# A change to a kernel

A Trainium2 kernel in Tile for eight cores. Each change is traced through the code before it is run; then its result is given, and at the end why.

## The inputs

From the reference program:

~~~python
D_MODEL = 1024
BATCH = 1
SEQ = 1024
DEPTH = 1
N_META = 16
BLOCK = 128
WINDOW = 128
N_PAD = BLOCK - N_META
ROPE_THETA = 10000.0
SWA_HEADS = 8
SWA_KV_HEADS = 2
SWA_HEAD_DIM = 64
MLA_HEADS = 4
MLA_Q_RANK = 256
MLA_KV_RANK = 256
MLA_NOPE_DIM = 128
MLA_ROPE_DIM = 64
MLA_V_DIM = 128
SWA_Q_COLS = SWA_HEADS * SWA_HEAD_DIM
SWA_KV_COLS = SWA_KV_HEADS * SWA_HEAD_DIM
MLA_OUT_COLS = MLA_HEADS * MLA_V_DIM
D_MIX = SWA_Q_COLS + MLA_OUT_COLS
IN_SPLITS = (SWA_Q_COLS, SWA_Q_COLS + SWA_KV_COLS, SWA_Q_COLS + 2 * SWA_KV_COLS,
             SWA_Q_COLS + 2 * SWA_KV_COLS + MLA_Q_RANK,
             SWA_Q_COLS + 2 * SWA_KV_COLS + MLA_Q_RANK + MLA_KV_RANK)
IN_COLS = SWA_Q_COLS + 2 * SWA_KV_COLS + MLA_Q_RANK + MLA_KV_RANK + MLA_ROPE_DIM
N_GROUPS = 4
EXPERTS_PER_GROUP = 8
N_EXPERTS = N_GROUPS * EXPERTS_PER_GROUP
TOP_K = 2
D_EXPERT = 256
LN_EPS = 1e-5
RMS_EPS = 1e-6
ALPHA = (2.0 * DEPTH) ** 0.25
BETA = (8.0 * DEPTH) ** -0.25
NEG = -1e30
~~~

The reference program's inputs, by name, type and shape, before any split over the cores:

~~~text
x: bfloat16 [1, 1024, 1024]
meta_tokens: bfloat16 [16, 1024]
ln_in_g: bfloat16 [1024]
ln_in_b: bfloat16 [1024]
w_in: bfloat16 [1, 1024, 1344]
swa_sinks: bfloat16 [1, 8]
mla_q_norm_g: bfloat16 [1, 256]
mla_w_uq: bfloat16 [1, 256, 768]
mla_kv_norm_g: bfloat16 [1, 256]
mla_w_ukv: bfloat16 [1, 256, 1024]
swa_out_norm_g: bfloat16 [1, 512]
mla_out_norm_g: bfloat16 [1, 512]
w_o: bfloat16 [1, 1024, 1024]
ln1_g: bfloat16 [1, 1024]
ln1_b: bfloat16 [1, 1024]
moe_w_group: bfloat16 [1, 1024, 4]
moe_b_group: bfloat16 [1, 4]
moe_w_router: bfloat16 [1, 1024, 32]
moe_b_router: bfloat16 [1, 32]
moe_w_gate: bfloat16 [1, 32, 1024, 256]
moe_w_up: bfloat16 [1, 32, 1024, 256]
moe_w_down: bfloat16 [1, 32, 256, 1024]
ln2_g: bfloat16 [1, 1024]
ln2_b: bfloat16 [1, 1024]
~~~

## The kernel

This version passes the check below. Parts that the changes do not touch are left out, as marked.

~~~python
import math
import numpy as np
import ml_dtypes
from contextlib import ExitStack
from concourse import mybir
import concourse.bass as bass
from concourse.libnrt import CoreAddress, get_dma_mask_from_physical
from concourse.replica_groups import logical_to_physical_core_id
BF = mybir.dt.bfloat16
F32 = mybir.dt.float32
U32 = mybir.dt.uint32
OP = mybir.AluOpType
AF = mybir.ActivationFunctionType
AX = mybir.AxisListType
G = [list(range(8))]
C8 = ("core_a", "core_b", "hbm")
ALPHA = 2.0 ** 0.25
LN_EPS = 1e-5
RMS_EPS = 1e-6
NEG = -1e30
CAP = 128
NROW = 8 * CAP
NK = NROW // 128
NT = 5
ACT_ONEHOT = (3,)
def input_shard_spec():
    return {
        "x": (None, C8, None),
        "moe_w_gate": (None, C8, None, None),
        "moe_w_up": (None, C8, None, None),
        "moe_w_down": (None, C8, None, None),
    }
# ... lines 33 to 36 left out
    def cs(pos):
        a = pos.astype(np.float32)[:, None] * inv[None, :]
        return np.cos(a).astype(np.float32), np.sin(a).astype(np.float32)
    cm, sm = cs(np.arange(16))
# ... lines 41 to 73 left out
    perm = np.zeros((128, 128))
# ... lines 75 to 84 left out
    cf = np.zeros((128, NROW), np.float32)
# ... lines 86 to 88 left out
def send_to(arm, home, src=None):
    node = arm.node_id_4 if arm is not None else 0
    to = logical_to_physical_core_id(home, node)
    me = int(arm) % 128 if arm is not None else logical_to_physical_core_id(src, node)
    return CoreAddress.from_physical(to), get_dma_mask_from_physical(me, to)
def kernel(tc, ins, outs):
    nc = tc.nc
    V, S, P, T, SY = nc.vector, nc.scalar, nc.gpsimd, nc.tensor, nc.sync
# ... lines 97 to 101 left out
    t_cf = nc.inline_tensor(cf_np, name="t_cf")
    pid = nc.partition_id()
    es = ExitStack()
    with es:
        p1 = es.enter_context(tc.tile_pool(name="p1", bufs=1))
        p3 = es.enter_context(tc.tile_pool(name="p3", bufs=2))
        p2 = es.enter_context(tc.tile_pool(name="p2", bufs=2))
        psb = es.enter_context(tc.tile_pool(name="psb", bufs=2, space=bass.MemoryType.PSUM))
        pss = es.enter_context(tc.tile_pool(name="pss", bufs=4, space=bass.MemoryType.PSUM))
        dp = es.enter_context(tc.tile_pool(name="dp", bufs=1, space=bass.MemoryType.DRAM))
        shared = {"w_in": "A", "XO": "A", "w_o": "F", "wx": "F", "PP": "A", "fin": "A",
                  "hT": "J", "QT": "J", "Psw": "G", "PswT": "H", "lnm_xh": "H",
                  "x_sb": "I", "xn1": "I", "wukT": "N", "h1T": "N", "QT2": "N", "agb": "B2", "go": "B2", "meta_kv": "B3", "nec": "B3", "lnx_h": "E", "cf": "E",  "olT": "O", "Qn": "O", "w_uv": "U", "q0": "U", "w_uq": "G", "cqT": "Z", "obb": "Z", "qas": "Z2", "ob_oT": "Z2",
                  "rowb": "Y", "yrec": "Y", "qaz": "K", "ob": "K", "meta_sb": "L", "qnT": "L", "qlT": "M", "e32": "M"}
        def t(shape, dt, name):
            if name in shared:
                return p1.tile(shape, dt, name=name, tag=shared[name])
            if name in ("h1p", "t1", "h2p", "t2", "lnx_xh", "hres2", "xr"):
                return p3.tile(shape, dt, name=name, tag="w4")
            return p1.tile(shape, dt, name=name)
        def big():
            return psb.tile([128, 1024], F32, tag="big", name="big")
        def sm():
            return pss.tile([128, 512], F32, tag="sm", name="sm")
        def smb():
            return pss.tile([128, 1024], BF, tag="sm", name="smb")
        ET = mybir.EngineType
        with tc.manual_schedule(engines={ET.PE, ET.DVE, ET.Activation, ET.Pool, ET.SP}):
# ... lines 130 to 137 left out
            voff = {}
            def row(n):
                return ins[n][:] if len(ins[n].shape) == 1 else ins[n][0]
            def vec_load(dst, rows, base):
                o = 0
                for n, k in rows:
                    S.dma_start(dst[o:o + k, :], row(n).rearrange("(k p) -> k p", p=128))
                    voff[n] = base + o
                    o += k
# ... lines 147 to 161 left out
            smask = t([128, 256], BF, "smask")
            SY.dma_start(smask[:], t_smask[bass.ds(pid, 1)].rearrange("o p c -> (o p) c"))
            mask = t([128, 1024], BF, "mask")
            SY.dma_start(mask[:], t_mask[bass.ds(pid, 1)].rearrange("o p c -> (o p) c"))
            def rows_bc(dst, n):
                SY.dma_start(dst, row(n).unsqueeze(0).to_broadcast([128, dst.shape[1]]))
            sb = t([128, 44], BF, "sb")
            rows_bc(sb[:, 36:44], "swa_sinks")
            rows_bc(sb[:, 0:4], "moe_b_group")
            rows_bc(sb[:, 4:36], "moe_b_router")
            sinkb, rbias = sb[:, 36:44], sb[:, 0:36]
            rowb = t([1, 6 * 1024], BF, "rowb")
            for k, n in enumerate(["ln_in_g", "ln_in_b", "ln1_g", "ln1_b", "ln2_g", "ln2_b"]):
                SY.dma_start(rowb[0:1, k * 1024:(k + 1) * 1024], row(n).unsqueeze(0))
            ident = cb[:, 0:128]
            perm = cb[:, 128:256]
            identf_t = t([128, 128], F32, "identf")
            identf = identf_t[:]
# ... lines 180 to 183 left out
            cosN, sinN = pt[:, 0:32], pt[:, 32:64]
            cosM, sinM = pt[0:16, 64:96], pt[0:16, 96:128]
            cosT, sinT = pt[:, 128:272], pt[:, 272:416]
            eloc = pt[:, 416:420]
# ... lines 188 to 206 left out
            vT = t([128, 28], F32, "vT")
            def vec_T(src, n, b):
                vps = smb()
                T.transpose(vps[:, 0:n], src[:], ident[0:n, 0:n])
                V.tensor_copy(vT[:, b:b + n], vps[:, 0:n])
            def vcol(n, k):
                return vT[:, voff[n] + k:voff[n] + k + 1]
            def rsqrt(out, in_ap, mul, eps, n, w=1):
                tmp = p2.tile([128, 8], F32, tag="rs_tmp", name="rs_tmp")
                V.tensor_scalar(tmp[0:n, 0:w], in_ap, mul, eps, OP.mult, OP.add)
                P.tensor_tensor(out, tmp[0:n, 0:w], mhalf[0:n, 0:w], OP.pow)
            def ln_stats(src, n, nm, st=None):
                if st is None:
                    st = t([128, 2, 6], F32, nm + "_st")
                    for k in range(2):
                        V.bn_stats(st[0:n, k], src[0:n, k * 512:(k + 1) * 512])
                mv = t([128, 2], F32, nm + "_mv")
                V.bn_aggr(mv[0:n], st[0:n])
                r = t([128, 1], F32, nm + "_r")
                rsqrt(r[0:n], mv[0:n, 1:2], 1.0, LN_EPS, n)
                return mv, r
            hT = t([128, 2, 8, 144], BF, "hT")
            XC, MC = slice(0, 128), slice(128, 144)
            def ln_scale(src, n, nm, mv, r):
                xh = t([n, 1024], F32, nm + "_xh")
                for i in range(2):
                    V.tensor_scalar(xh[:, i * 512:(i + 1) * 512], src[:, i * 512:(i + 1) * 512], mv[0:n, 0:1], r[0:n],
                                    OP.subtract, OP.mult)
                return xh
            def ln_transpose(xh, n, nm):
                hf = t([128, 8, n], F32, nm + "_h")
                o_ = 0 if n == 128 else 128
                pss_ = []
                for i in range(2):
                    ps = sm()
                    pss_.append(ps)
                    for k in range(4):
                        T.transpose(ps[:, k * n:(k + 1) * n], xh[:, (4 * i + k) * 128:(4 * i + k + 1) * 128],
                                    identf[0:n, 0:n])
                for k in range(4):
                    V.tensor_scalar(hf[:, k], pss_[0][:, k * n:(k + 1) * n], vcol("ln_in_g", k), vcol("ln_in_b", k), OP.mult, OP.add)
                    S.activation(hf[:, 4 + k], pss_[1][:, k * n:(k + 1) * n], AF.Identity, bias=vcol("ln_in_b", 4 + k),
                                 scale=vcol("ln_in_g", 4 + k))
                V.tensor_copy(hT[:, 0, 0:4, o_:o_ + n], hf[:, 0:4])
                S.copy(hT[:, 0, 4:8, o_:o_ + n], hf[:, 4:8])
                for hs in (slice(0, 4), slice(4, 8)):
                    V.tensor_tensor(hT[:, 1, hs, o_:o_ + n], hf[:, hs], hT[:, 0, hs, o_:o_ + n], OP.subtract)
            def nat(ps, cols, n, lo, w, split=2, part=None):
                last = split * 8 - 1
                for i in range(split * 8):
                    if part is None or i // 8 == part:
                        T.matmul(ps[0:n, 0:w], hT[:, i // 8, i % 8, cols], w_in[:, i % 8, lo:lo + w], start=(i == 0), stop=(i == last))
                return ps
            def rope_nat(src, n, H, c_, s_, tag):
                ta = p2.tile([128, H, 2, 32], F32, tag="wa", name=tag + "a")
                tb = p2.tile([128, H, 2, 32], F32, tag="wb", name=tag + "b")
                sv = src.rearrange("p (h t c) -> p h t c", t=2, c=32)
                cb_ = c_.unsqueeze(1).unsqueeze(1).to_broadcast([n, H, 2, 32])
                sb_ = s_.unsqueeze(1).to_broadcast([n, H, 32])
                V.tensor_tensor(ta[0:n], sv, cb_, OP.mult)
                V.scalar_tensor_tensor(tb[0:n, :, 0], sv[:, :, 1], -1.0, sb_, OP.mult, OP.mult)
                V.tensor_tensor(tb[0:n, :, 1], sv[:, :, 0], sb_, OP.mult)
                return ta, tb
# ... lines 270 to 272 left out
            def ssq_of(ps, n, w, tag):
                junk = p2.tile([128, 512], BF, tag="sg", name="junk")
                ssq = t([128, 1], F32, tag + "_ssq")
                S.activation(junk[0:n, 0:w], ps, AF.Square, accum_out=ssq[0:n])
                rr = t([128, 1], F32, tag + "_rr")
                rsqrt(rr[0:n], ssq[0:n], 1.0 / w, RMS_EPS, n)
                return rr
            def kv_chain(ps, n, c_, s_, dst_nat, tag):
                rr = ssq_of(ps[0:n, 0:256], n, 256, tag)
                ta, tb = rope_nat(ps[0:n, 256:320], n, 1, c_, s_, "kr")
                krd = p2.tile([128, 2, 64], BF, tag="krd", name="krd")
                V.tensor_tensor(krd[0:n], ta[0:n].rearrange("p h t c -> p h (t c)").to_broadcast([n, 2, 64]),
                                tb[0:n].rearrange("p h t c -> p h (t c)").to_broadcast([n, 2, 64]), OP.add)
                V.tensor_scalar(dst_nat, ps[0:n, 0:256], rr[0:n], None, OP.mult)
                tp = smb()
                w = n
                T.transpose(tp[:, 2 * w:3 * w], krd[0:n].rearrange("p a b -> p (a b)"), ident[0:n, 0:n])
                T.transpose(tp[:, 0:w], dst_nat[:, 0:128], ident[0:n, 0:n])
                T.transpose(tp[:, w:2 * w], dst_nat[:, 128:256], ident[0:n, 0:n])
                return tp
            mvx, rx = ln_stats(x_sb, 128, "lnx")
            V.tensor_copy(identf_t[:], ident)
            vec_T(vecA, 16, 0)
            xh = ln_scale(x_sb, 128, "lnx", mvx, rx)
            ln_transpose(xh, 128, "lnx")
            kvp = nat(sm(), XC, 128, 1024, 320)
            mvm, rm = ln_stats(meta_sb, 16, "lnm")
            mh = ln_scale(meta_sb, 16, "lnm", mvm, rm)
            vps_ = nat(sm(), XC, 128, 640, 128, 1)
            tpx = kv_chain(kvp, 128, cosN, sinN, agb[:, 0:256], "kvx")
            V.tensor_copy(agb[:, 256:640], tpx[:, 0:384])
            every = t([128, 8, 640], BF, "every")
            with tc.collective(replica_groups=G, shared_outs=[every[:]], sems=1) as cc:
                (rs,) = cc.sems
                cc.remote_dma_broadcast_einops(every[:], agb[:], remote_sem=rs, repeat="R p f -> S p R f")
                cc.wait_inc(rs, 16, acquire=[every[:]])
            ag2 = t([128, 256], BF, "ag2")
            S.copy(ag2[:, 128:256], vps_[:, 0:128])
            ln_transpose(mh, 16, "lnm")
            kps = sm()
            for k in range(8):
                T.matmul(kps[:, 0:144], w_in[:, k, 512:640], hT[:, 0, k, :], start=(k == 0), stop=(k == 7))
            kar = t([128, 144], BF, "kar")
            S.copy(kar[:], kps[:, 0:144])
            cq = nat(sm(), XC, 128, 768, 256, 2, 0)
            pr = sm()
            T.matmul(pr[:, 0:144], perm, kar[:], start=True, stop=True)
            ka1 = t([128, 144], F32, "ka1")
            ka2 = t([128, 144], F32, "ka2")
            kaT = t([128, 144], BF, "kaT")
            V.tensor_tensor(ka1[:], kar[:], cosT, OP.mult)
            V.tensor_tensor(ka2[:], pr[:, 0:144], sinT, OP.mult)
            V.tensor_tensor(ag2[:, 0:128], ka1[:, 0:128], ka2[:, 0:128], OP.add)
            V.tensor_tensor(every2[:, 0, 0:16], ka1[:, 128:144], ka2[:, 128:144], OP.add)
            with tc.collective(replica_groups=G, shared_outs=[every2[:, 1:9]], sems=1) as cc:
                (rs,) = cc.sems
                cc.remote_dma_broadcast_einops(every2[:, 1:9], ag2[:], remote_sem=rs, repeat="R p f -> S p R f")
                cc.wait_inc(rs, 16, acquire=[every2[:, 1:9]])
            nat(cq, XC, 128, 768, 256, 2, 1)
            rq = ssq_of(cq[:, 0:256], 128, 256, "cq")
            mkv = nat(sm(), MC, 16, 1024, 320)
            vec_T(vecB, 12, 16)
            gkv = voff["mla_kv_norm_g"]
            gkvs = t([128, 2], F32, "gkvs")
            SC = 192 ** -0.5
            V.tensor_scalar(gkvs[:], vT[:, gkv:gkv + 2], SC, None, OP.mult)
            wukT = t([128, 4, 2, 128], BF, "wukT")
            wtp = smb()
            for h in range(4):
                for k in range(2):
                    j = h * 2 + k
                    T.transpose(wtp[:, j * 128:(j + 1) * 128], w_ukv[:, k, h * 256:h * 256 + 128], ident)
            S.copy(wukT[:].rearrange("p h k c -> p (h k c)"), wtp[:])
            cqn = p2.tile([128, 256], F32, tag="sg", name="cqn")
            V.tensor_scalar(cqn[:], cq[:, 0:256], rq[:], None, OP.mult)
            qps = nat(sm(), XC, 128, 0, 512, 1)
            tp = sm()
            for k in range(2):
                T.transpose(tp[:, k * 128:(k + 1) * 128], cqn[:, k * 128:(k + 1) * 128], identf)
            cqT = t([128, 2, 2, 128], BF, "cqT")
            cqf = p2.tile([128, 2, 128], F32, tag="sg", name="cqf")
            for k in range(2):
                V.tensor_scalar(cqf[:, k], tp[:, k * 128:(k + 1) * 128], vcol("mla_q_norm_g", k), None, OP.mult)
            V.tensor_copy(cqT[:, 0], cqf[:])
            V.tensor_tensor(cqT[:, 1], cqf[:], cqT[:, 0], OP.subtract)
            w_o = t([128, 8, 1024], BF, "w_o")
            wg = t([128, 4, 8, 256], BF, "wg")
            wu = t([128, 4, 8, 256], BF, "wu")
            wd = t([128, 4, 2, 1024], BF, "wd")
            V.tensor_copy(w_o[0:1, 0, 0:1], every2[0:1, 1, 0:1])
            SY.dma_start(w_o[:], ins["w_o"][0].rearrange("(k p) c -> p k c", p=128))
            w_r = t([128, 8, 36], BF, "w_r")
            SY.dma_start(w_r[:, :, 0:4], ins["moe_w_group"][0].rearrange("(k p) c -> p k c", p=128))
            SY.dma_start(w_r[:, :, 4:36], ins["moe_w_router"][0].rearrange("(k p) c -> p k c", p=128))
            def w_load(e):
                SY.dma_start(wg[:, e], ins["moe_w_gate"][0, e].rearrange("(k p) c -> p k c", p=128))
                SY.dma_start(wu[:, e], ins["moe_w_up"][0, e].rearrange("(k p) c -> p k c", p=128))
                SY.dma_start(wd[:, e], ins["moe_w_down"][0, e].rearrange("(k p) c -> p k c", p=128))
            w_load(0)
            w_load(1)
            ypack = dp.tile([2 * NROW, 1024], BF, name="ypack")
            SY.dma_start(ypack[:].rearrange("(z p) f -> p z f", p=128), zt[:].unsqueeze(1).to_broadcast([128, 2 * NK, 1024]))
            w_load(2)
            w_load(3)
            cf = t([128, NROW], F32, "cf")
            SY.dma_start(cf[:], t_cf[:])
            iotaR = cf[:]
            qn = sm()
            for h in range(4):
                for i in range(4):
                    T.matmul(qn[:, h * 128:(h + 1) * 128], w_uq[:, i % 2, h * 192:h * 192 + 128], cqT[:, i // 2, i % 2], start=(i == 0), stop=(i == 3))
            qr = sm()
            for i in range(4):
                T.matmul(qr[:, 0:256], cqT[:, i // 2, i % 2], w_uq[:, i % 2].rearrange("p (h c) -> p h c", c=192)[:, :, 128:192],
                         start=(i == 0), stop=(i == 3))
            tpm = kv_chain(mkv, 16, cosM, sinM, meta_kv[:], "kvm")
            V.tensor_copy(meta_kvT[:], tpm[:, 0:48])
            bc = t([128, 6144], BF, "bc")
            P.partition_broadcast(bc[:], rowb[:])
            gin, bin_, g1, b1, g2, b2 = [bc[:, k * 1024:(k + 1) * 1024] for k in range(6)]
            hA = xh
            for i in range(2):
                cs_ = slice(i * 512, (i + 1) * 512)
                P.tensor_tensor(hA[:, cs_], xh[:, cs_], gin[:, cs_], OP.mult)
                P.tensor_tensor(hA[:, cs_], hA[:, cs_], bin_[:, cs_], OP.add)
                P.tensor_scalar(hA[:, cs_], hA[:, cs_], ALPHA, None, OP.mult)
            for c, d in ((0, 0), (1, 1), (2, 4)):
                P.tensor_copy(rkb[:, :, :, d], vconst[:, :, c:c + 1].to_broadcast([128, 8, NT]))
            tile_thr = t([128, 7], F32, "tile_thr")
            P.tensor_scalar(tile_thr[:], iota128[:, 1:8], 128.0, 0.5, OP.mult, OP.add)
            ta, tb = rope_nat(qps[:], 128, 8, cosA, sinA, "qa")
            qas = t([128, 4, 2, 64], BF, "qas")
            V.tensor_tensor(qas[:].rearrange("p m a c -> p a m c"), ta[:].rearrange("p (a m) t c -> p a m (t c)", a=2),
                            tb[:].rearrange("p (a m) t c -> p a m (t c)", a=2), OP.add)
            qnT = t([128, 2, 4, 128], BF, "qnT")
            S.copy(qnT[:, 0].rearrange("p h q -> p (h q)"), qn[:])
            V.tensor_tensor(qnT[:, 1].rearrange("p h q -> p (h q)"), qn[:], qnT[:, 0].rearrange("p h q -> p (h q)"), OP.subtract)
            tp = smb()
            for m in range(4):
                T.transpose(tp[:, m * 128:(m + 1) * 128], qas[:, m].rearrange("p a c -> p (a c)"), ident)
            vpm = nat(sm(), MC, 16, 640, 128, 1)
            S.copy(every2[0:16, 0, 128:256], vpm[0:16, 0:128])
            qlT = t([128, 2, 4, 128], BF, "qlT")
            qls = [sm(), sm()]
            for k in range(2):
                for h in range(4):
                    for i in range(2):
                        T.matmul(qls[k][:, h * 128:(h + 1) * 128], wukT[:, h, k], qnT[:, i, h], start=(i == 0), stop=(i == 1))
            ta, tb = rope_nat(qr[:, 0:256], 128, 4, cosQ, sinQ, "qr")
            qrs = t([128, 256], BF, "qrs")
            V.tensor_tensor(qrs[:], tb[:].rearrange("p h t c -> p (h t c)"), ta[:].rearrange("p h t c -> p (h t c)"), OP.add)
            V.tensor_copy(qaz[0:64, 0].rearrange("p m q -> p (m q)"), tp[0:64, 0:512])
            S.copy(qaz[64:128, 1].rearrange("p m q -> p (m q)"), tp[64:128, 0:512])
            tp = smb()
            for k in range(2):
                T.transpose(tp[:, k * 128:(k + 1) * 128], qrs[:, k * 128:(k + 1) * 128], ident)
            V.tensor_scalar(qlT[:, 0].rearrange("p h q -> p (h q)"), qls[0][:], gkvs[:, 0:1], None, OP.mult)
            S.activation(qlT[:, 1].rearrange("p h q -> p (h q)"), qls[1][:], AF.Copy, scale=gkvs[:, 1:2])
            for a in range(2):
                b = slice(64 * a, 64 * a + 64)
                V.tensor_copy(qrT[b].rearrange("p (m a) q -> p m a q", a=2)[:, :, a],
                              tp[b, 0:256].rearrange("p (m q) -> p m q", m=2))
            mps = sm()
            for h in range(4):
                o_ = mps[:, h * 16:(h + 1) * 16]
                T.matmul(o_, qlT[:, 0, h], meta_kvT[:, 0], start=True, stop=False)
                T.matmul(o_, qlT[:, 1, h], meta_kvT[:, 1], start=False, stop=False)
                T.matmul(o_, qrT[:, h], meta_kvT[:, 2], start=False, stop=True)
            msc = t([128, 4, 16], F32, "msc")
            V.tensor_copy(msc[:].rearrange("p h k -> p (h k)"), mps[:, 0:64])
            mmax = t([128, 4], F32, "mmax")
            V.tensor_reduce(mmax[:], msc[:], axis=AX.X, op=OP.max)
            pkv = t([128, 256], BF, "pkv")
            V.tensor_copy(pkv[:], every2[:, bass.ds(pid, 1)].rearrange("p o c -> p (o c)"))
            smax = t([128, 8], F32, "smax")
            nsm = t([128, 8], F32, "nsm")
            ssum = t([128, 8], F32, "ssum")
            Psw = t([128, 8, 256], BF, "Psw")
            PswT = t([128, 8, 2, 128], BF, "PswT")
            HS = [slice(0, 4), slice(4, 8)]
            def swa_scores(gq):
                sps = big()
                sv = sps[:].rearrange("p (h k) -> p h k", k=256)
                for m in range(4):
                    T.matmul(sv[:, m], ident, smask[:], start=True, stop=False, skip_group_check=True)
                    T.matmul(sv[:, m, 128:256], qaz[:, gq, m], ag2[:, 0:128], start=False, stop=False, skip_group_check=True)
                    T.matmul(sv[:, m, 0:128], qaz[:, gq, m], pkv[:, 0:128], start=False, stop=True, skip_group_check=True)
                return sv
            def swa_soft(gq, sv):
                hs = HS[gq]
                V.tensor_reduce(smax[:, hs], sv, axis=AX.X, op=OP.max)
                V.tensor_tensor(smax[:, hs], smax[:, hs], sinkb[:, hs], OP.max)
                V.tensor_scalar(nsm[:, hs], smax[:, hs], -1.0, None, OP.mult)
                for m in range(4):
                    h = 4 * gq + m
                    S.activation(Psw[:, h], sv[:, m], AF.Exp, bias=nsm[:, h:h + 1], accum_out=ssum[:, h:h + 1])
            def swa_pT(gq):
                tp = smb()
                for m in range(4):
                    h = 4 * gq + m
                    for b in range(2):
                        j = m * 2 + b
                        T.transpose(tp[:, j * 128:(j + 1) * 128], Psw[:, h, b * 128:(b + 1) * 128], ident)
                V.tensor_copy(PswT[:, HS[gq]].rearrange("p h b q -> p (h b q)"), tp[:])
            def swa_pv(gq):
                for m in range(4):
                    h = 4 * gq + m
                    T.matmul(oa[:, h * 64:(h + 1) * 64], PswT[:, h, 0], pkv[:, 128 + 64 * gq:192 + 64 * gq], start=True, stop=False)
                    T.matmul(oa[:, h * 64:(h + 1) * 64], PswT[:, h, 1], ag2[:, 128 + 64 * gq:192 + 64 * gq], start=False, stop=True)
# ... lines 482 to 485 left out
            PP = t([128, 4 * 1040 + 4 * 9 * 128], BF, "PP")
            Pm = PP[:, 0:4160].rearrange("p (h k) -> p h k", h=4)
            PmT = PP[:, 4160:].rearrange("p (h j q) -> p h j q", h=4, j=9)
            olT = t([128, 4, 2, 128], BF, "olT")
            def m_scores(h):
                sp = big()
                for n in range(2):
                    o_ = sp[:, n * 512:(n + 1) * 512]
                    js = slice(4 * n, 4 * n + 4)
                    T.matmul(o_, ident, mask[:, n * 512:(n + 1) * 512], start=True, stop=False)
                    T.matmul(o_, qlT[:, 0, h], ev[:, js, 256:384], start=False, stop=False)
                    T.matmul(o_, qlT[:, 1, h], ev[:, js, 384:512], start=False, stop=False)
                    T.matmul(o_, qrT[:, h], ev[:, js, 512:640], start=False, stop=True)
                return sp
            def m_max(h, sp):
                V.tensor_reduce(mx[:, h:h + 1], sp[:], axis=AX.X, op=OP.max)
                V.tensor_scalar(nmx[:, h:h + 1], mx[:, h:h + 1], mmax[:, h:h + 1], -1.0, OP.max, OP.mult)
                S.activation(Pm[:, h, 0:1024], sp[:], AF.Exp, bias=nmx[:, h:h + 1], accum_out=msum[:, h, 0:1])
                S.activation(Pm[:, h, 1024:1040], msc[:, h], AF.Exp, bias=nmx[:, h:h + 1], accum_out=msum[:, h, 1:2])
            def m_pT(h):
                tp = smb()
                for j in range(8):
                    T.transpose(tp[:, j * 128:(j + 1) * 128], Pm[:, h, j * 128:(j + 1) * 128], ident)
                tpm_ = smb()
                T.transpose(tpm_[0:16, 0:128], Pm[:, h, 1024:1040], ident)
                V.tensor_copy(PmT[:, h, 0:8].rearrange("p j q -> p (j q)"), tp[:])
                V.tensor_copy(PmT[0:16, h, 8], tpm_[0:16, 0:128])
            def m_pv(h):
                olp = sm()
                for c in range(2):
                    o_ = olp[:, c * 128:(c + 1) * 128]
                    for j in range(8):
                        T.matmul(o_, ev[:, j, c * 128:(c + 1) * 128], PmT[:, h, j], start=(j == 0), stop=False)
                    T.matmul(o_, meta_kv[:, c * 128:(c + 1) * 128], PmT[0:16, h, 8], start=False, stop=True)
                return olp
# ... lines 521 to 525 left out
            def ob_out(h, olp):
                V.tensor_copy(olT[:, h].rearrange("p c q -> p (c q)"), olp[:, 0:256])
                V.tensor_tensor(ms1[:, h:h + 1], msum[:, h, 0:1], msum[:, h, 1:2], OP.add)
                V.reciprocal(mrec[:, h:h + 1], ms1[:, h:h + 1])
            def ob_mm(h):
                obp = sm()
                for c in range(2):
                    T.matmul(obp[:, 0:128], olT[:, h, c], w_uv[:, c, h], start=(c == 0), stop=(c == 1))
                V.tensor_scalar(obb[:, h], obp[:, 0:128], mrec[:, h:h + 1], None, OP.mult)
                junk = p2.tile([128, 512], BF, tag="sg", name="junk")
                S.activation(junk[:, 0:128], obb[:, h], AF.Square, accum_out=ssb[:, h:h + 1])
            def ob_T(h):
                tp = smb()
                T.transpose(tp[:, 0:128], obb[:, h], ident)
                V.tensor_scalar(obT[:, h], tp[:, 0:128], vT[:, 24 + h:25 + h], None, OP.mult)
            def o_mm(ps, oT, k, k0, start, stop):
                for n in range(2):
                    T.matmul(ps[n], oT[:, k], w_o[:, k0 + k, H2[n]], start=start, stop=stop)
            w_uv = t([128, 2, 4, 128], BF, "w_uv")
            for c in range(2):
                V.tensor_scalar(w_uv[:, c], w_ukv[:, c].rearrange("p (h c) -> p h c", c=256)[:, :, 128:256],
                                vT[:, gkv + c:gkv + c + 1], None, OP.mult)
            H2 = [slice(0, 512), slice(512, 1024)]
            m_max(0, m_scores(0))
            m_max(1, m_scores(1))
            m_pT(0)
            swa_soft(0, swa_scores(0))
            olp = m_pv(0)
            ob_out(0, olp)
            m_pT(1)
            swa_soft(1, swa_scores(1))
            sk = t([128, 8], F32, "sk")
            V.tensor_tensor(sk[:], sinkb, smax[:], OP.subtract)
            S.activation(sk[:], sk[:], AF.Exp)
            olp = m_pv(1)
# ... lines 561 to 625 left out
            for i in range(2):
                V.scalar_tensor_tensor(xn1[:, H2[i]], t1[:, H2[i]], r1[:], b1[:, H2[i]], OP.mult, OP.add)
            def transposed(dst, src, act_only=False):
                for i in range(2):
                    tp = smb()
                    for k in range(4):
                        kk = 4 * i + k
                        T.transpose(tp[:, k * 128:(k + 1) * 128], src[:, kk * 128:(kk + 1) * 128], ident)
                    d = dst[:, 4 * i:4 * i + 4].rearrange("p k q -> p (k q)")
                    if i and not act_only:
                        V.tensor_copy(d, tp[:, 0:512])
                    else:
                        S.copy(d, tp[:, 0:512])
            hall = dp.tile([1024, 1024], BF, name="hall")
# ... lines 640 to 669 left out
            cc.remote_dma_broadcast_einops(hall[512:1024], xn1[64:128], remote_sem=cc.sems[2], repeat="R p f -> S (R p) f")
            cc.wait_inc(cc.sems[1], 16, acquire=[route[:]])
            cc.wait_inc(cc.sems[0], 16, acquire=[hall[0:512]])
            cc.wait_inc(cc.sems[2], 16, acquire=[hall[512:1024]])
            ccx.__exit__(None, None, None)
            ngm = t([128, 1], F32, "ngm")
# ... lines 676 to 708 left out
            M = t([128, 8, 4], BF, "Mx")
# ... lines 710 to 728 left out
            XO = t([128, NT * 2048], BF, "XO")
# ... lines 730 to 734 left out
            def onehot(e):
                pos = posm[:, :, e] if e < 4 else posx[:]
                if e in ACT_ONEHOT:
                    for r in range(8):
                        S.activation(Oh[:, e, r], iota1b, AF.Abs, bias=pos[:, r:r + 1], scale=-1.0)
                    S.activation(Oh[:, e], Oh[:, e], AF.Relu, bias=1.0, scale=-1.0)
                else:
                    V.tensor_tensor(
                        Oh[:, e], iota1b.unsqueeze(1).to_broadcast([128, 8, 128]),
                        pos.unsqueeze(2).to_broadcast([128, 8, 128]), OP.is_equal)
            def warm(n):
                dm = sm()
                for _ in range(n):
                    T.matmul(dm[:, 0:128], ident, ident, start=True, stop=True, skip_group_check=True)
            def lists(e, lp):
                for r in range(8):
                    T.matmul(lp[:, e * 5:e * 5 + 5], Oh[:, e, r], rkb[:, r, e], start=(r == 0), stop=(r == 7))
            def gather(e, lp):
                with nc.allow_low_precision("row numbers"):
                    V.tensor_reduce(idxg[:, e:e + 1], lp[:, e * 5:e * 5 + 2], axis=AX.X, op=OP.add)
                P.indirect_dma_start(out=xg[:, e], out_offset=None, in_=hall[:],
                                     in_offset=bass.IndirectOffsetOnAxis(ap=idxg[:, e:e + 1], axis=0))
            def slot_rows(es_, lp):
                ee = slice(es_[0], es_[-1] + 1, es_[1] - es_[0] if len(es_) > 1 else 1)
                V.tensor_copy(li[:, ee], lp[:, 0:25].rearrange("p (e c) -> p e c", c=5)[:, ee])
            def slot_ends(ee=slice(0, NT)):
                rw = p2.tile([128, 3, NT], F32, tag="rw", name="rw")
                V.scalar_tensor_tensor(rw[:, 0, ee], li[:, ee, 4], float(CAP), li[:, ee, 2], OP.mult, OP.add)
                V.tensor_scalar(rw[:, 1, ee], li[:, ee, 3], -8192.0, 8192.0, OP.mult, OP.add)
                V.tensor_scalar(rw[:, 2, ee], li[:, ee, 2], CAP - 0.5, float(NROW - CAP), OP.is_gt, OP.mult)
                V.tensor_tensor(rw[:, 0, ee], rw[:, 0, ee], rw[:, 1, ee], OP.add)
                V.tensor_tensor(idxs[:, ee], rw[:, 0, ee], rw[:, 2, ee], OP.add)
            def exp_front(e):
                xT = p2.tile([128, 8, 128], BF, tag="wa", name="xT")
                transposed(xT, xg[:, e], act_only=e == 0)
                return xT
            def exp_gu_mm(e, xT):
                gu = big()
                gp, up = gu[:, 0:256], gu[:, 256:512]
                for w, ps in ((wg[:, e] if e < 4 else wxg, gp), (wu[:, e] if e < 4 else wxu, up)):
                    for f in range(2):
                        for k in range(8):
                            T.matmul(ps[:, f * 128:(f + 1) * 128], w[:, k, f * 128:(f + 1) * 128], xT[:, k],
                                     start=(k == 0), stop=(k == 7))
                return gp, up
            def exp_act(gu):
                gp, up = gu
                sg = p2.tile([128, 256], F32, tag="sg", name="sg")
                S.activation(sg[:], gp[:, 0:256], AF.Silu)
                hid = p2.tile([128, 2, 128], BF, tag="hid", name="hid")
                V.tensor_tensor(hid[:].rearrange("p f q -> p (f q)"), up[:, 0:256], sg[:], OP.mult)
                return hid
            def exp_down(e, hid):
                ed = wd[:, e] if e < 4 else wxd
                ysb = p2.tile([128, 1024], BF, tag="wb", name="ysb")
                yps = [sm(), sm()]
                for n in range(2):
                    for f in range(2):
                        T.matmul(yps[n][:], hid[:, f], ed[:, f, H2[n]], start=(f == 0), stop=(f == 1))
                V.tensor_copy(ysb[:, H2[0]], yps[0][:])
                S.copy(ysb[:, H2[1]], yps[1][:])
                P.indirect_dma_start(out=ypack[:], out_offset=bass.IndirectOffsetOnAxis(ap=idxs[:, e:e + 1], axis=0),
                                     in_=ysb[:], in_offset=None, bounds_check=2 * NROW - 1, oob_is_err=False)
            def extra_ranks():
                V.tensor_tensor(jr4[:], rkb[:, :, 0:4, 2], exoh[:].unsqueeze(1).to_broadcast([128, 8, 4]), OP.mult)
                with nc.allow_low_precision("ranks are small integers"):
                    V.tensor_reduce(rkb[:, :, 4, 2], jr4[:], axis=AX.X, op=OP.add)
            def extra_pos(off):
                V.tensor_tensor(jx[:], posm[:], exoh[:].unsqueeze(1).to_broadcast([128, 8, 4]), OP.mult)
                V.tensor_reduce(posx[:], jx[:], axis=AX.X, op=OP.add)
                V.tensor_scalar(posx[:], posx[:], off, None, OP.add)
            def wx_load(ex):
                exr = nc.sync.value_load(ex, min_val=0, max_val=3)
                for dst, n in ((wxg, "moe_w_gate"), (wxu, "moe_w_up"), (wxd, "moe_w_down")):
                    SY.dma_start(dst, ins[n][0, bass.ds(exr, 1)].rearrange("o (k p) c -> p (o k) c", p=128))
# ... lines 810 to 912 left out
            QT = t([128, NK, 128], BF, "QT")
            def q_T():
                tp = smb()
                for k in range(NK):
                    T.transpose(tp[:, k * 128:(k + 1) * 128], Qn[:, k * 128:(k + 1) * 128], ident)
                return tp
            fl = nc.values_load(flags[0:1, 1:2], min_val=0, max_val=127)
            exp_down(4, hid)
            yrec = t([128, 2, NK, 512], BF, "yrec")
            def returned(part, cc):
                for n in range(2):
                    cc.remote_dma_broadcast_einops(yrec[:, n], ypack[part * NROW:(part + 1) * NROW, H2[n]], remote_sem=cc.sems[n],
                                                   rearrange="R (S p) f -> S p R f")
                for n in range(2):
                    cc.wait_inc(cc.sems[n], 16, acquire=[yrec[:, n]])
            V.tensor_tensor(Qn[:], Qn[:], q0[:], OP.add)
            tq = q_T()
# ... lines 930 to 997 left out
            with tc.collective(replica_groups=G, shared_outs=[fin[:]], sems=2) as cc:
                for i in range(2):
                    V.scalar_tensor_tensor(ob[:, H2[i]], t2[:, H2[i]], r2[:], b2[:, H2[i]], OP.mult, OP.add)
                for arm in tc.SwitchCoreId([ET.Pool], n=128):
# ... lines 1002 to 1007 left out
                    if r == 0:
                        n_ = sum(send_to(None, home, home + q)[1].bit_count() for q in range(8))
                        for i in range(2):
                            cc.wait_inc(cc.sems[i], n_, acquire=[fin[:, i]])
            with tc.If(pid == 0):
                for i in range(2):
                    SY.dma_start(outs[0][0].rearrange("(r p) f -> p r f", p=128)[:, :, H2[i]], fin[:, i])
~~~

## The check

Each version is built for the chip and then run in the instruction-level simulator with its race detector on. The run must end, and the outputs must be finite and agree with the reference within bounds. A version can fail by a data race, a semaphore race, a deadlock, NaN or inf, wrong values, a read of memory that it has not written, or a refusal by the build. The simulator fills memory that was never written with NaN and refuses most reads of bytes that still belong to an earlier tile. Tile gives a tile its slot at its first write; tiles of one tag take their slots in the order in which the code first writes them, while other ready work may be reordered; a deadlock over slots is found when the kernel is built. The race detector takes semaphore waits and drains, with what follows from them, as order. Queue order serves between TensorE's matmuls and transposes, except in the row-tile case below; on another engine it does not order a compute instruction's write after an earlier compute instruction's read, whatever the distance. It also counts as data races, when nothing orders them, two engines on one PSUM bank and 32-partition quadrant, reads included; two matmuls from different row tiles of one tiling mode into one bank and quadrant; and two Pool instructions in which different Q7 cores both read or both write the same 16 partitions, the cores being counted from each operand's start partition. A wait on an engine's compute instruction covers its earlier compute instructions. Most reads of SBUF or PSUM bytes last written under another tensor's name are refused, padding included.

## Change 1, to the kernel above

~~~diff
--- before.py
+++ after.py
@@ -109,10 +109,10 @@
         psb = es.enter_context(tc.tile_pool(name="psb", bufs=2, space=bass.MemoryType.PSUM))
         pss = es.enter_context(tc.tile_pool(name="pss", bufs=4, space=bass.MemoryType.PSUM))
         dp = es.enter_context(tc.tile_pool(name="dp", bufs=1, space=bass.MemoryType.DRAM))
-        shared = {"w_in": "A", "XO": "A", "w_o": "F", "wx": "F", "PP": "A", "fin": "A",
+        shared = {"w_in": "A", "XO": "A", "w_o": "F", "wx": "F", "PP": "Y", "fin": "A",
                   "hT": "J", "QT": "J", "Psw": "G", "PswT": "H", "lnm_xh": "H",
-                  "x_sb": "I", "xn1": "I", "wukT": "N", "h1T": "N", "QT2": "N", "agb": "B2", "go": "B2", "meta_kv": "B3", "nec": "B3", "lnx_h": "E", "cf": "E",  "olT": "O", "Qn": "O", "w_uv": "U", "q0": "U", "w_uq": "G", "cqT": "Z", "obb": "Z", "qas": "Z2", "ob_oT": "Z2",
-                  "rowb": "Y", "yrec": "Y", "qaz": "K", "ob": "K", "meta_sb": "L", "qnT": "L", "qlT": "M", "e32": "M"}
+                  "x_sb": "I", "xn1": "I", "wukT": "N", "h1T": "N", "QT2": "N", "agb": "B2", "go": "B2", "oa_oT": "B2", "lnm_h": "B4", "ka1": "B4", "meta_kv": "B3", "nec": "B3", "lnx_h": "E", "cf": "E",  "olT": "O", "Qn": "O", "w_uv": "U", "q0": "U", "w_uq": "G", "cqT": "Z", "obb": "Z", "qas": "Z2", "ob_oT": "Z2",
+                  "yrec": "Y", "qaz": "K", "ob": "K", "meta_sb": "L", "qnT": "L", "qlT": "M", "e32": "M"}
         def t(shape, dt, name):
             if name in shared:
                 return p1.tile(shape, dt, name=name, tag=shared[name])
@@ -170,9 +170,9 @@
             rows_bc(sb[:, 0:4], "moe_b_group")
             rows_bc(sb[:, 4:36], "moe_b_router")
             sinkb, rbias = sb[:, 36:44], sb[:, 0:36]
-            rowb = t([1, 6 * 1024], BF, "rowb")
+            bc = t([128, 6144], BF, "bc")
             for k, n in enumerate(["ln_in_g", "ln_in_b", "ln1_g", "ln1_b", "ln2_g", "ln2_b"]):
-                SY.dma_start(rowb[0:1, k * 1024:(k + 1) * 1024], row(n).unsqueeze(0))
+                SY.dma_start(bc[0:1, k * 1024:(k + 1) * 1024], row(n).unsqueeze(0))
             ident = cb[:, 0:128]
             perm = cb[:, 128:256]
             identf_t = t([128, 128], F32, "identf")
@@ -297,8 +297,7 @@
             ln_transpose(xh, 128, "lnx")
             kvp = nat(sm(), XC, 128, 1024, 320)
             mvm, rm = ln_stats(meta_sb, 16, "lnm")
-            mh = ln_scale(meta_sb, 16, "lnm", mvm, rm)
-            vps_ = nat(sm(), XC, 128, 640, 128, 1)
+            cq = nat(sm(), XC, 128, 768, 256, 2, 0)
             tpx = kv_chain(kvp, 128, cosN, sinN, agb[:, 0:256], "kvx")
             V.tensor_copy(agb[:, 256:640], tpx[:, 0:384])
             every = t([128, 8, 640], BF, "every")
@@ -306,36 +305,15 @@
                 (rs,) = cc.sems
                 cc.remote_dma_broadcast_einops(every[:], agb[:], remote_sem=rs, repeat="R p f -> S p R f")
                 cc.wait_inc(rs, 16, acquire=[every[:]])
+            nat(cq, XC, 128, 768, 256, 2, 1)
+            vec_T(vecB, 12, 16)
+            mh = ln_scale(meta_sb, 16, "lnm", mvm, rm)
+            rq = ssq_of(cq[:, 0:256], 128, 256, "cq")
+            vps_ = nat(sm(), XC, 128, 640, 128, 1)
             ag2 = t([128, 256], BF, "ag2")
             S.copy(ag2[:, 128:256], vps_[:, 0:128])
-            ln_transpose(mh, 16, "lnm")
-            kps = sm()
-            for k in range(8):
-                T.matmul(kps[:, 0:144], w_in[:, k, 512:640], hT[:, 0, k, :], start=(k == 0), stop=(k == 7))
-            kar = t([128, 144], BF, "kar")
-            S.copy(kar[:], kps[:, 0:144])
-            cq = nat(sm(), XC, 128, 768, 256, 2, 0)
-            pr = sm()
-            T.matmul(pr[:, 0:144], perm, kar[:], start=True, stop=True)
-            ka1 = t([128, 144], F32, "ka1")
-            ka2 = t([128, 144], F32, "ka2")
-            kaT = t([128, 144], BF, "kaT")
-            V.tensor_tensor(ka1[:], kar[:], cosT, OP.mult)
-            V.tensor_tensor(ka2[:], pr[:, 0:144], sinT, OP.mult)
-            V.tensor_tensor(ag2[:, 0:128], ka1[:, 0:128], ka2[:, 0:128], OP.add)
-            V.tensor_tensor(every2[:, 0, 0:16], ka1[:, 128:144], ka2[:, 128:144], OP.add)
-            with tc.collective(replica_groups=G, shared_outs=[every2[:, 1:9]], sems=1) as cc:
-                (rs,) = cc.sems
-                cc.remote_dma_broadcast_einops(every2[:, 1:9], ag2[:], remote_sem=rs, repeat="R p f -> S p R f")
-                cc.wait_inc(rs, 16, acquire=[every2[:, 1:9]])
-            nat(cq, XC, 128, 768, 256, 2, 1)
-            rq = ssq_of(cq[:, 0:256], 128, 256, "cq")
-            mkv = nat(sm(), MC, 16, 1024, 320)
-            vec_T(vecB, 12, 16)
-            gkv = voff["mla_kv_norm_g"]
-            gkvs = t([128, 2], F32, "gkvs")
-            SC = 192 ** -0.5
-            V.tensor_scalar(gkvs[:], vT[:, gkv:gkv + 2], SC, None, OP.mult)
+            cqn = p2.tile([128, 256], F32, tag="sg", name="cqn")
+            V.tensor_scalar(cqn[:], cq[:, 0:256], rq[:], None, OP.mult)
             wukT = t([128, 4, 2, 128], BF, "wukT")
             wtp = smb()
             for h in range(4):
@@ -343,9 +321,6 @@
                     j = h * 2 + k
                     T.transpose(wtp[:, j * 128:(j + 1) * 128], w_ukv[:, k, h * 256:h * 256 + 128], ident)
             S.copy(wukT[:].rearrange("p h k c -> p (h k c)"), wtp[:])
-            cqn = p2.tile([128, 256], F32, tag="sg", name="cqn")
-            V.tensor_scalar(cqn[:], cq[:, 0:256], rq[:], None, OP.mult)
-            qps = nat(sm(), XC, 128, 0, 512, 1)
             tp = sm()
             for k in range(2):
                 T.transpose(tp[:, k * 128:(k + 1) * 128], cqn[:, k * 128:(k + 1) * 128], identf)
@@ -355,11 +330,76 @@
                 V.tensor_scalar(cqf[:, k], tp[:, k * 128:(k + 1) * 128], vcol("mla_q_norm_g", k), None, OP.mult)
             V.tensor_copy(cqT[:, 0], cqf[:])
             V.tensor_tensor(cqT[:, 1], cqf[:], cqT[:, 0], OP.subtract)
+            ln_transpose(mh, 16, "lnm")
+            qn = sm()
+            for h in range(4):
+                for i in range(4):
+                    T.matmul(qn[:, h * 128:(h + 1) * 128], w_uq[:, i % 2, h * 192:h * 192 + 128], cqT[:, i // 2, i % 2], start=(i == 0), stop=(i == 3))
+            qr = sm()
+            for i in range(4):
+                T.matmul(qr[:, 0:256], cqT[:, i // 2, i % 2], w_uq[:, i % 2].rearrange("p (h c) -> p h c", c=192)[:, :, 128:192],
+                         start=(i == 0), stop=(i == 3))
+            qnT = t([128, 2, 4, 128], BF, "qnT")
+            S.copy(qnT[:, 0].rearrange("p h q -> p (h q)"), qn[:])
+            V.tensor_tensor(qnT[:, 1].rearrange("p h q -> p (h q)"), qn[:], qnT[:, 0].rearrange("p h q -> p (h q)"), OP.subtract)
+            kps = sm()
+            for k in range(8):
+                T.matmul(kps[:, 0:144], w_in[:, k, 512:640], hT[:, 0, k, :], start=(k == 0), stop=(k == 7))
+            kar = t([128, 144], BF, "kar")
+            S.copy(kar[:], kps[:, 0:144])
+            mkv = nat(sm(), MC, 16, 1024, 320)
+            ta, tb = rope_nat(qr[:, 0:256], 128, 4, cosQ, sinQ, "qr")
+            qrs = t([128, 256], BF, "qrs")
+            V.tensor_tensor(qrs[:], tb[:].rearrange("p h t c -> p (h t c)"), ta[:].rearrange("p h t c -> p (h t c)"), OP.add)
+            pr = sm()
+            T.matmul(pr[:, 0:144], perm, kar[:], start=True, stop=True)
+            ka1 = t([128, 144], F32, "ka1")
+            ka2 = t([128, 144], F32, "ka2")
+            V.tensor_tensor(ka1[:], kar[:], cosT, OP.mult)
+            V.tensor_tensor(ka2[:], pr[:, 0:144], sinT, OP.mult)
+            V.tensor_tensor(ag2[:, 0:128], ka1[:, 0:128], ka2[:, 0:128], OP.add)
+            V.tensor_tensor(every2[:, 0, 0:16], ka1[:, 128:144], ka2[:, 128:144], OP.add)
+            with tc.collective(replica_groups=G, shared_outs=[every2[:, 1:9]], sems=1) as cc:
+                (rs,) = cc.sems
+                cc.remote_dma_broadcast_einops(every2[:, 1:9], ag2[:], remote_sem=rs, repeat="R p f -> S p R f")
+                cc.wait_inc(rs, 16, acquire=[every2[:, 1:9]])
+            gkv = voff["mla_kv_norm_g"]
+            gkvs = t([128, 2], F32, "gkvs")
+            SC = 192 ** -0.5
+            V.tensor_scalar(gkvs[:], vT[:, gkv:gkv + 2], SC, None, OP.mult)
+            qlT = t([128, 2, 4, 128], BF, "qlT")
+            qls = [sm(), sm()]
+            for k in range(2):
+                for h in range(4):
+                    for i in range(2):
+                        T.matmul(qls[k][:, h * 128:(h + 1) * 128], wukT[:, h, k], qnT[:, i, h], start=(i == 0), stop=(i == 1))
+            tp = smb()
+            for k in range(2):
+                T.transpose(tp[:, k * 128:(k + 1) * 128], qrs[:, k * 128:(k + 1) * 128], ident)
+            V.tensor_scalar(qlT[:, 0].rearrange("p h q -> p (h q)"), qls[0][:], gkvs[:, 0:1], None, OP.mult)
+            S.activation(qlT[:, 1].rearrange("p h q -> p (h q)"), qls[1][:], AF.Copy, scale=gkvs[:, 1:2])
+            for a in range(2):
+                b = slice(64 * a, 64 * a + 64)
+                V.tensor_copy(qrT[b].rearrange("p (m a) q -> p m a q", a=2)[:, :, a],
+                              tp[b, 0:256].rearrange("p (m q) -> p m q", m=2))
+            tpm = kv_chain(mkv, 16, cosM, sinM, meta_kv[:], "kvm")
+            V.tensor_copy(meta_kvT[:], tpm[:, 0:48])
+            def meta_scores():
+                mps = sm()
+                for h in range(4):
+                    o_ = mps[:, h * 16:(h + 1) * 16]
+                    T.matmul(o_, qlT[:, 0, h], meta_kvT[:, 0], start=True, stop=False)
+                    T.matmul(o_, qlT[:, 1, h], meta_kvT[:, 1], start=False, stop=False)
+                    T.matmul(o_, qrT[:, h], meta_kvT[:, 2], start=False, stop=True)
+                V.tensor_copy(msc[:].rearrange("p h k -> p (h k)"), mps[:, 0:64])
+                V.tensor_reduce(mmax[:], msc[:], axis=AX.X, op=OP.max)
+            msc = t([128, 4, 16], F32, "msc")
+            mmax = t([128, 4], F32, "mmax")
             w_o = t([128, 8, 1024], BF, "w_o")
             wg = t([128, 4, 8, 256], BF, "wg")
             wu = t([128, 4, 8, 256], BF, "wu")
             wd = t([128, 4, 2, 1024], BF, "wd")
-            V.tensor_copy(w_o[0:1, 0, 0:1], every2[0:1, 1, 0:1])
+            P.tensor_copy(w_o[0:1, 0, 0:1], every2[0:1, 1, 0:1])
             SY.dma_start(w_o[:], ins["w_o"][0].rearrange("(k p) c -> p k c", p=128))
             w_r = t([128, 8, 36], BF, "w_r")
             SY.dma_start(w_r[:, :, 0:4], ins["moe_w_group"][0].rearrange("(k p) c -> p k c", p=128))
@@ -377,18 +417,7 @@
             cf = t([128, NROW], F32, "cf")
             SY.dma_start(cf[:], t_cf[:])
             iotaR = cf[:]
-            qn = sm()
-            for h in range(4):
-                for i in range(4):
-                    T.matmul(qn[:, h * 128:(h + 1) * 128], w_uq[:, i % 2, h * 192:h * 192 + 128], cqT[:, i // 2, i % 2], start=(i == 0), stop=(i == 3))
-            qr = sm()
-            for i in range(4):
-                T.matmul(qr[:, 0:256], cqT[:, i // 2, i % 2], w_uq[:, i % 2].rearrange("p (h c) -> p h c", c=192)[:, :, 128:192],
-                         start=(i == 0), stop=(i == 3))
-            tpm = kv_chain(mkv, 16, cosM, sinM, meta_kv[:], "kvm")
-            V.tensor_copy(meta_kvT[:], tpm[:, 0:48])
-            bc = t([128, 6144], BF, "bc")
-            P.partition_broadcast(bc[:], rowb[:])
+            P.partition_broadcast(bc[:], bc[0:1])
             gin, bin_, g1, b1, g2, b2 = [bc[:, k * 1024:(k + 1) * 1024] for k in range(6)]
             hA = xh
             for i in range(2):
@@ -400,50 +429,21 @@
                 P.tensor_copy(rkb[:, :, :, d], vconst[:, :, c:c + 1].to_broadcast([128, 8, NT]))
             tile_thr = t([128, 7], F32, "tile_thr")
             P.tensor_scalar(tile_thr[:], iota128[:, 1:8], 128.0, 0.5, OP.mult, OP.add)
-            ta, tb = rope_nat(qps[:], 128, 8, cosA, sinA, "qa")
             qas = t([128, 4, 2, 64], BF, "qas")
-            V.tensor_tensor(qas[:].rearrange("p m a c -> p a m c"), ta[:].rearrange("p (a m) t c -> p a m (t c)", a=2),
-                            tb[:].rearrange("p (a m) t c -> p a m (t c)", a=2), OP.add)
-            qnT = t([128, 2, 4, 128], BF, "qnT")
-            S.copy(qnT[:, 0].rearrange("p h q -> p (h q)"), qn[:])
-            V.tensor_tensor(qnT[:, 1].rearrange("p h q -> p (h q)"), qn[:], qnT[:, 0].rearrange("p h q -> p (h q)"), OP.subtract)
-            tp = smb()
-            for m in range(4):
-                T.transpose(tp[:, m * 128:(m + 1) * 128], qas[:, m].rearrange("p a c -> p (a c)"), ident)
-            vpm = nat(sm(), MC, 16, 640, 128, 1)
-            S.copy(every2[0:16, 0, 128:256], vpm[0:16, 0:128])
-            qlT = t([128, 2, 4, 128], BF, "qlT")
-            qls = [sm(), sm()]
-            for k in range(2):
-                for h in range(4):
-                    for i in range(2):
-                        T.matmul(qls[k][:, h * 128:(h + 1) * 128], wukT[:, h, k], qnT[:, i, h], start=(i == 0), stop=(i == 1))
-            ta, tb = rope_nat(qr[:, 0:256], 128, 4, cosQ, sinQ, "qr")
-            qrs = t([128, 256], BF, "qrs")
-            V.tensor_tensor(qrs[:], tb[:].rearrange("p h t c -> p (h t c)"), ta[:].rearrange("p h t c -> p (h t c)"), OP.add)
-            V.tensor_copy(qaz[0:64, 0].rearrange("p m q -> p (m q)"), tp[0:64, 0:512])
-            S.copy(qaz[64:128, 1].rearrange("p m q -> p (m q)"), tp[64:128, 0:512])
-            tp = smb()
-            for k in range(2):
-                T.transpose(tp[:, k * 128:(k + 1) * 128], qrs[:, k * 128:(k + 1) * 128], ident)
-            V.tensor_scalar(qlT[:, 0].rearrange("p h q -> p (h q)"), qls[0][:], gkvs[:, 0:1], None, OP.mult)
-            S.activation(qlT[:, 1].rearrange("p h q -> p (h q)"), qls[1][:], AF.Copy, scale=gkvs[:, 1:2])
-            for a in range(2):
-                b = slice(64 * a, 64 * a + 64)
-                V.tensor_copy(qrT[b].rearrange("p (m a) q -> p m a q", a=2)[:, :, a],
-                              tp[b, 0:256].rearrange("p (m q) -> p m q", m=2))
-            mps = sm()
-            for h in range(4):
-                o_ = mps[:, h * 16:(h + 1) * 16]
-                T.matmul(o_, qlT[:, 0, h], meta_kvT[:, 0], start=True, stop=False)
-                T.matmul(o_, qlT[:, 1, h], meta_kvT[:, 1], start=False, stop=False)
-                T.matmul(o_, qrT[:, h], meta_kvT[:, 2], start=False, stop=True)
-            msc = t([128, 4, 16], F32, "msc")
-            V.tensor_copy(msc[:].rearrange("p h k -> p (h k)"), mps[:, 0:64])
-            mmax = t([128, 4], F32, "mmax")
-            V.tensor_reduce(mmax[:], msc[:], axis=AX.X, op=OP.max)
+            def swa_q_mm():
+                return nat(sm(), XC, 128, 0, 512, 1)
+            def swa_q(qps):
+                ta, tb = rope_nat(qps[:], 128, 8, cosA, sinA, "qa")
+                V.tensor_tensor(qas[:].rearrange("p m a c -> p a m c"), ta[:].rearrange("p (a m) t c -> p a m (t c)", a=2),
+                                tb[:].rearrange("p (a m) t c -> p a m (t c)", a=2), OP.add)
+                tp = smb()
+                for m in range(4):
+                    T.transpose(tp[:, m * 128:(m + 1) * 128], qas[:, m].rearrange("p a c -> p (a c)"), ident)
+                vpm = nat(sm(), MC, 16, 640, 128, 1)
+                S.copy(every2[0:16, 0, 128:256], vpm[0:16, 0:128])
+                V.tensor_copy(qaz[0:64, 0].rearrange("p m q -> p (m q)"), tp[0:64, 0:512])
+                S.copy(qaz[64:128, 1].rearrange("p m q -> p (m q)"), tp[64:128, 0:512])
             pkv = t([128, 256], BF, "pkv")
-            V.tensor_copy(pkv[:], every2[:, bass.ds(pid, 1)].rearrange("p o c -> p (o c)"))
             smax = t([128, 8], F32, "smax")
             nsm = t([128, 8], F32, "nsm")
             ssum = t([128, 8], F32, "ssum")
@@ -542,13 +542,19 @@
                 for n in range(2):
                     T.matmul(ps[n], oT[:, k], w_o[:, k0 + k, H2[n]], start=start, stop=stop)
             w_uv = t([128, 2, 4, 128], BF, "w_uv")
+            H2 = [slice(0, 512), slice(512, 1024)]
+            sp = m_scores(0)
+            meta_scores()
+            m_max(0, sp)
+            sp = m_scores(1)
+            qps = swa_q_mm()
+            m_max(1, sp)
+            m_pT(0)
+            swa_q(qps)
+            V.tensor_copy(pkv[:], every2[:, bass.ds(pid, 1)].rearrange("p o c -> p (o c)"))
             for c in range(2):
                 V.tensor_scalar(w_uv[:, c], w_ukv[:, c].rearrange("p (h c) -> p h c", c=256)[:, :, 128:256],
                                 vT[:, gkv + c:gkv + c + 1], None, OP.mult)
-            H2 = [slice(0, 512), slice(512, 1024)]
-            m_max(0, m_scores(0))
-            m_max(1, m_scores(1))
-            m_pT(0)
             swa_soft(0, swa_scores(0))
             olp = m_pv(0)
             ob_out(0, olp)
~~~

### Trace

1. The diff, hunk by hunk.
 - Tags: `PP` moves A to Y; `rowb` leaves Y; `oa_oT` joins B2; `lnm_h`, `ka1` share new B4.
 - `rowb` goes; `bc` is allocated early and six DMAs fill `bc[0:1]`.
 - `cq` part 0 moves before the kvx `kv_chain`; part 1, `vecB`, `mh`, `rq`, `vps_`, `cqn` follow the first collective.
 - The MLA query path (`qn`, `qr`, `qnT`, `qls`, `qlT`, `qrT`) moves up; the second collective now follows `qrs`; `kvm` comes after `qrT`; `kaT` goes.
 - Meta scores become a function; the `w_o` gate moves from V to P.
 - `partition_broadcast` works from `bc[0:1]` into `bc`.
 - SWA query work becomes `swa_q_mm`/`swa_q`, called between MLA score steps; the `pkv` copy and `w_uv` move later.

2. Tags A and Y. `swa_q_mm` and `vpm` read `w_in` after `m_max(0, sp)` has written `Pm`. Would `PP` wait for `w_in` and close a cycle? `PP` is now in Y, whose other tile is `yrec`, written after `exp_down(4, hid)`. `PP` takes Y freely; `w_in` is last read in `swa_q`, and `XO` comes much later. No cycle.

3. Space. `PP` has 4160+4608 = 8768 bf16, 17536 B; `yrec` is 16384 B, so Y grows by 1152 B. Tag A is set by `w_in`, 8*1344*2 = 21504 B, unchanged if so shaped. `bc` (12288 B) existed already under its own tag. B4 holds 512 and 576 B that were separate, saving 512; `kaT` drops 288; `oa_oT` loses its own slot. Growth is a few hundred bytes at most; the full total cannot be formed from the printed lines.

4. B4 and B2. `lnm_h` is written and last read inside `ln_transpose(mh, 16, "lnm")`; `ka1` is first written after `pr`. In order. For B2, `agb` ends with the first broadcast; `oa_oT` and `go` are written in left-out lines. By name `oa_oT` is the attention output transpose, but those lines are not printed; no fault is shown.

5. Other tags with moved users. L: `meta_sb` is last read by `ln_scale(meta_sb...)`, before `qnT`. G: `w_uq` is last read by `qr`, before `Psw` in `swa_soft`. H: `lnm_xh` is last read by the meta transposes, before `PswT`. Z2: `qas` is first written inside `swa_q`, before the `ob_oT` work. J: `hT` is read up to `vpm`; `QT` is far later. M, N and Z keep their order.

6. PSUM tag "sm", four slots, PE order fixed by the manual schedule. Does any allocation meet four live tiles? `cq` opens with `kvp` live; then `tpx`: its first transpose needs `krd`, and `kvp` is fully read by code before it. `vecB`'s tile, then `vps_`, find `cq` plus finished tiles. `cqn` reads `cq` before `wtp`. `tp`, the two meta tiles, `qn`, `qr`: each predecessor is evacuated in code. `kps` with `qr` live; `mkv` with `qr`; `qr` ends at `rope_nat`, before `pr`. `pr` is read by `ka2`. At `qls`: `mkv`, `qls0`, `qls1` live. Then `tp = smb()` makes exactly four: `mkv`, `qls0`, `qls1`, `tp`. A strict rotation would want `mkv`'s slot here, yet the allocator takes from a free pool, and `pr` is free. The older code likewise held `mkv` across `wtp`, `qps`, `tp`, `qn`, `qr`, so rotation is not in force. It fits.

7. Later tiles. The kvm `tp` starts after `qls` and `qrT` reads. `mps` ends before `m_scores(1)`. Then `qps`, `tp` and `tpm_` of `m_pT(0)`: three. In `swa_q`, `qps` is read by rope before the next `tp`; then `vpm`. Even with `oa` counted live, four suffice. Tag "big": `m_scores(0)`, `m_scores(1)`, then `swa_scores(0)` after `m_max(0)`. Two slots suffice.

8. Cross-engine cycle? PE runs scores 0, `mps`, scores 1, `qps`, then the transposes of `Pm`. V runs `msc`, `mmax`, `m_max(0)`, `m_max(1)`, copies, rope. Each waits only on earlier code. `mmax` is written in `meta_scores()` before `m_max(0, sp)` reads it.

9. Accumulation in `cq`. Part 0 has `start` at i=0, part 1 `stop` at i=15, with transposes into other tiles between. The Trainium skill's PSUM page says a first matmul clears only its own bank's bits; two live tiles never share a bank, so `cq`'s partial sum stays.

10. PSUM bank conflicts. `swa_q`: V reads `tp[0:64]`, S reads `tp[64:128]`, different quadrants. `qn`: V's subtract needs S's `qnT[:, 0]`, so it is ordered. `mps` has only V as reader. `ln_transpose` gives V and S separate tiles. All row operands start at partition 0. Clean.

11. `P.partition_broadcast(bc[:], bc[0:1])`. Does it read bytes never written? Six DMAs of 1024 cover columns 0 to 6143 of partition 0, under the name `bc`. Source and destination overlap on partition 0, but each element there is rewritten with its own value, so any read order yields the same data. The source starts at partition 0 as `rowb` did. The Trainium skill does not say whether this instruction refuses overlap; a builder check is the remaining doubt. Later Pool readers of `gin` use the same start partition and the same cores.

12. `P.tensor_copy(w_o[0:1, 0, 0:1], every2[0:1, 1, 0:1])`. Both operands are SBUF bf16, legal on Pool. It holds Pool until the second gather arrives. Which Pool work follows? Broadcast, `hA`, `rkb`. The `rsqrt` calls of `cq` and `kvm` and the sending of `ag2` precede it, so no core withholds its send. The following `w_o` DMA is ordered after it by the tile dependency.

13. Moved data reads. `vcol("mla_q_norm_g", k)` and `gkvs` follow `vec_T(vecB, 12, 16)`. `kps` and `mkv` follow the meta `ln_transpose`. `ag2` has both halves written before its broadcast. `pkv` is copied after `swa_q` writes `every2[0:16, 0, 128:256]` and after the moved write of `every2[:, 0, 0:16]`, so core 0 gets the meta values; the remaining block-0 filling is left out and untouched. `swa_scores(0)` follows `pkv`. `w_uv` precedes `ob_mm`. Closures `msc`, `mmax`, `qas`, `pkv` are bound before their calls.

14. Tag "sg", two slots: cq's `junk`, `cqn`, `cqf`, kvm's `junk` are each read before the second successor. "wa"/"wb" hold kr, qr, kr, qa in turn, each consumed at once.

15. Weighing: no printed line shows a failure. The riskiest new access is the in-place broadcast in `bc`, closed by partition 0 being fully written and receiving its own values; next is the four-tile peak at the `qrs` transpose, closed by `pr` being free. The forecast is a pass.

Verdict before the run: it passes the check (chance of passing: 79 in 100).

### Result

The version passed the check.

## Why change 1 passed

A near version deadlocked:

~~~text
concourse.bass_interp.DeadlockException: Deadlock detected!
Tile PP_528 (needed by I-562, InstActivation from kernel.py::504) is waiting for a slot of tag 'A' of pool 'p1' (bufs=1); all of that tag's slots are held by w_in_130.
If the tiles on a line above must be live at the same time, raise bufs= for their tag or give some of them another tag.
Core 0, ins I-563, InstActivation from kernel.py::505 deadlocked waiting for instruction I-562, InstActivation from kernel.py::504 to start in instruction I-563
Core 0, ins I-584, InstActivation from kernel.py::504 deadlocked waiting for instruction I-563, InstActivation from kernel.py::505 to start in instruction I-584
[cut]
~~~

From that version to this one:

~~~diff
--- before.py
+++ after.py
@@ -110,8 +110,8 @@
         pss = es.enter_context(tc.tile_pool(name="pss", bufs=4, space=bass.MemoryType.PSUM))
         dp = es.enter_context(tc.tile_pool(name="dp", bufs=1, space=bass.MemoryType.DRAM))
-        shared = {"w_in": "A", "XO": "A", "w_o": "F", "wx": "F", "PP": "A", "fin": "A",
+        shared = {"w_in": "A", "XO": "A", "w_o": "F", "wx": "F", "PP": "Y", "fin": "A",
                   "hT": "J", "QT": "J", "Psw": "G", "PswT": "H", "lnm_xh": "H",
-                  "x_sb": "I", "xn1": "I", "wukT": "N", "h1T": "N", "QT2": "N", "agb": "B2", "go": "B2", "meta_kv": "B3", "nec": "B3", "lnx_h": "E", "cf": "E",  "olT": "O", "Qn": "O", "w_uv": "U", "q0": "U", "w_uq": "G", "cqT": "Z", "obb": "Z", "qas": "Z2", "ob_oT": "Z2",
-                  "rowb": "Y", "yrec": "Y", "qaz": "K", "ob": "K", "meta_sb": "L", "qnT": "L", "qlT": "M", "e32": "M"}
+                  "x_sb": "I", "xn1": "I", "wukT": "N", "h1T": "N", "QT2": "N", "agb": "B2", "go": "B2", "oa_oT": "B2", "lnm_h": "B4", "ka1": "B4", "meta_kv": "B3", "nec": "B3", "lnx_h": "E", "cf": "E",  "olT": "O", "Qn": "O", "w_uv": "U", "q0": "U", "w_uq": "G", "cqT": "Z", "obb": "Z", "qas": "Z2", "ob_oT": "Z2",
+                  "yrec": "Y", "qaz": "K", "ob": "K", "meta_sb": "L", "qnT": "L", "qlT": "M", "e32": "M"}
         def t(shape, dt, name):
             if name in shared:
@@ -171,7 +171,7 @@
             rows_bc(sb[:, 4:36], "moe_b_router")
             sinkb, rbias = sb[:, 36:44], sb[:, 0:36]
-            rowb = t([1, 6 * 1024], BF, "rowb")
+            bc = t([128, 6144], BF, "bc")
             for k, n in enumerate(["ln_in_g", "ln_in_b", "ln1_g", "ln1_b", "ln2_g", "ln2_b"]):
-                SY.dma_start(rowb[0:1, k * 1024:(k + 1) * 1024], row(n).unsqueeze(0))
+                SY.dma_start(bc[0:1, k * 1024:(k + 1) * 1024], row(n).unsqueeze(0))
             ident = cb[:, 0:128]
             perm = cb[:, 128:256]
@@ -418,6 +418,5 @@
             SY.dma_start(cf[:], t_cf[:])
             iotaR = cf[:]
-            bc = t([128, 6144], BF, "bc")
-            P.partition_broadcast(bc[:], rowb[:])
+            P.partition_broadcast(bc[:], bc[0:1])
             gin, bin_, g1, b1, g2, b2 = [bc[:, k * 1024:(k + 1) * 1024] for k in range(6)]
             hA = xh
~~~

The change sends `swa_q_mm()` and the `vpm` product, both readers of `w_in`, to a point after `m_max(0, sp)`, whose activations are the first writes of `PP` (through `Pm`). Under one tag with `bufs=1`, a tile gets its slot at its first write, once the earlier holder is released, and `w_in` is released only after its last reader.

The near version kept `"PP": "A"`. Its message says so: `PP_528` waits for tag 'A', "all of that tag's slots are held by w_in_130", and I-563 waits behind I-562. The cut text does not show the return edge, but the printed code gives it. The `vpm` product in `swa_q` reads `w_in`, and it follows the transposes of `Pm` in `m_pT(0)`, both in the PE order and in the first writes of tag "sm". So `w_in` cannot be released before the blocked activations have run.

In this version `"PP": "Y"` breaks the edge. Y's only other printed tile is `yrec`, allocated after `exp_down(4, hid)`. `rowb` has left Y because the six DMAs now fill `bc[0:1]` and `P.partition_broadcast(bc[:], bc[0:1])` works in place. `XO`, still in A, comes after all printed `w_in` reads. In the kernel before the change those reads preceded `m_max(0, m_scores(0))`, so sharing A was safe. The rule comes from the stated slot behaviour and the message.

The trace in hindsight. The forecast was right. Step 2 decided it: it asked whether `PP` would wait for `w_in` and closed on tag Y.
Step 12 holds: the `rsqrt` calls of `cq` and `kvm` and the sending of `ag2` all stand above the gate. Its list of the Pool work that follows leaves out `tile_thr`.
Step 3's sizes recount: 8768 bf16 are 17536 B, 1152 above `yrec`.
Two details are wrong on reading. Step 6 says that each predecessor is evacuated, yet the second meta tile starts before the first is read, and `qr` starts before `qn` is read; only two tiles are live each time, so four slots suffice. Step 14 says that the `junk` tiles are read; they are only written, and the two slots still suffice.
The pass settles step 11's doubt about overlap for builder and simulator; on a chip it is not run. Steps 3, 4 and 13 leaned on left-out lines. Step 6 inferred free-pool slots from the older code, and the run does not contradict it.

To carry over. When a change moves a tile's last reads past the first write of another tile, check whether the two share a tag with `bufs=1`, and follow the in-order queues from the blocked write back to those reads.
